# A change to a kernel

A Trainium2 kernel in raw Bass for eight cores. Each change is traced through the code before it is run; then its result is given, and at the end why.

## The inputs

From the reference program:

~~~python
D_MODEL = 1024
BATCH = 1
SEQ = 512
DEPTH = 2
DEC_BATCH = 1
DEC_SEQ = 64
PAST_LEN = 512
CHUNK = 64
N_A_LAYERS = DEPTH // 2
N_B_LAYERS = DEPTH - N_A_LAYERS
MLSTM_HEADS = 8
MLSTM_QK_DIM = D_MODEL // (2 * MLSTM_HEADS)
MLSTM_V_DIM = D_MODEL // MLSTM_HEADS
MLSTM_IN_WIDTH = 2 * MLSTM_HEADS * MLSTM_QK_DIM + MLSTM_HEADS * MLSTM_V_DIM + D_MODEL + 2 * MLSTM_HEADS
GATE_SOFTCAP = 15.0
SB_HEADS = 8
SB_HEAD_DIM = D_MODEL // SB_HEADS
SB_QUERY_BLOCK = 128
D_FF = 2816
CONV_WIDTH = 3
NORM_EPS = 1e-6
NEG_BIG = -1e30
kernel_name = "yoco_mlstm_stickbreaking_convffn_step"
_drawn_inputs = setup_inputs
def setup_inputs(seed: int = 0) -> dict:
    key = jax.random.key(seed)
    ks = jax.random.split(key, 24)
    f32 = jnp.float32
    D = D_MODEL
    def nrm(k, shape, scale):
        return jax.random.normal(k, shape, f32) * scale
    b_gates = jnp.concatenate([nrm(ks[10], (N_A_LAYERS, MLSTM_HEADS), 0.1),
                               3.0 + nrm(ks[11], (N_A_LAYERS, MLSTM_HEADS), 0.1)], axis=-1)
    return {
        'x_prompt': nrm(ks[0], (BATCH, SEQ, D), 1.0),
        'x_sample': nrm(ks[1], (DEC_BATCH, DEC_SEQ, D), 1.0),
        'cache_k': nrm(ks[2], (DEC_BATCH, PAST_LEN, SB_HEADS, SB_HEAD_DIM), 1.0),
        'cache_v': nrm(ks[3], (DEC_BATCH, PAST_LEN, SB_HEADS, SB_HEAD_DIM), 1.0),
        'state_mlstm_c': nrm(ks[4], (N_A_LAYERS, DEC_BATCH, MLSTM_HEADS, MLSTM_QK_DIM, MLSTM_V_DIM), 0.1),
        'state_mlstm_n': nrm(ks[5], (N_A_LAYERS, DEC_BATCH, MLSTM_HEADS, MLSTM_QK_DIM), 0.1),
        'state_mlstm_m': nrm(ks[6], (N_A_LAYERS, DEC_BATCH, MLSTM_HEADS), 0.5),
        'state_ffn_conv': nrm(ks[7], (DEPTH, DEC_BATCH, CONV_WIDTH - 1, D_FF), 1.0),
        'g_mix_norm': 1.0 + nrm(ks[8], (DEPTH, D), 0.02),
        'w_mlstm_in': nrm(ks[9], (N_A_LAYERS, D, MLSTM_IN_WIDTH), D ** -0.5),
        'b_mlstm_gates': b_gates,
        'g_mlstm_out': 1.0 + nrm(ks[12], (N_A_LAYERS, D), 0.02),
        'w_mlstm_out': nrm(ks[13], (N_A_LAYERS, D, D), D ** -0.5),
        'g_kv_norm': 1.0 + nrm(ks[14], (D,), 0.02),
        'w_kv': nrm(ks[15], (D, 2 * D), D ** -0.5),
        'w_sb_q': nrm(ks[16], (N_B_LAYERS, D, D), D ** -0.5),
        'w_sb_o': nrm(ks[17], (N_B_LAYERS, D, D), D ** -0.5),
        'g_ffn_norm': 1.0 + nrm(ks[18], (DEPTH, D), 0.02),
        'w_ffn_up': nrm(ks[19], (DEPTH, D, 2 * D_FF), D ** -0.5),
        'w_ffn_conv': nrm(ks[20], (DEPTH, CONV_WIDTH, D_FF), CONV_WIDTH ** -0.5),
        'b_ffn_conv': nrm(ks[21], (DEPTH, D_FF), 0.02),
        'w_ffn_down': nrm(ks[22], (DEPTH, D_FF, D), D_FF ** -0.5),
        'g_final': 1.0 + nrm(ks[23], (D,), 0.02),
    }
def setup_inputs(seed=0):
    import zlib
    import numpy as np
    out = dict(_drawn_inputs(seed))
    spreads = {}
    factors = {'state_mlstm_n': 64.0,
     'state_mlstm_m': 3.321,
     'g_mlstm_out': 4.769,
     'g_kv_norm': 8.239,
     'b_ffn_conv': 4.036,
     'g_final': 24.25,
     'cache_k': 10.779,
     'g_ffn_norm': 2.749}
    for name, (base, spread) in spreads.items():
        noise = np.random.default_rng([zlib.crc32(name.encode()), seed]).standard_normal(out[name].shape)
        drawn = base * np.exp(spread * noise) if base else spread * noise
        out[name] = __import__('jax').numpy.asarray(drawn.astype(out[name].dtype))
    for name, factor in factors.items():
        out[name] = (out[name] * factor).astype(out[name].dtype)
    return out
~~~

## The kernel

This version passes the check below. Parts that the changes do not touch are left out, as marked.

~~~python
import numpy as np
import concourse.bass as bass
import concourse.mybir as mybir
from contextlib import ExitStack
P = 128
D, KT = 1024, 8
NT, OLD = 512, 384
W = 128
TS, PAST = 64, 512
HEAD = 62
OWN = 65
SHARE = W - TS
H, PAIRS, DK, DV, DH = 8, 4, 64, 128, 128
DA = DV + 1
FF, FT = 2816, 22
# ... lines 16 to 20 left out
GROUPS, GH = 2, 4
# ... lines 22 to 24 left out
LAST = OLD
EXT = OLD + NT
RUNS = (("A", LAST), ("B", 0)) + tuple(("A", w) for w in WINDOWS) + (("A", LAST), ("B", 1))
FAST_RUNS = 2
C_MIXA, C_OUT, C_FFNA, C_KV, C_MIXB, C_FFNB = 0, 8, 16, 24, 32, 40
# ... lines 30 to 32 left out
OFF_K, OFF_V, OFF_Q, OFF_O, OFF_OUT = 0, 4, 12, 16, 24
OFF_FFN = 32
FG, LAG = FT // 2, 2
# ... lines 36 to 51 left out
OFF_VB, OFF_OB, OFF_FFNB = 0, 8, 16
NB = OFF_FFNB + len(FFN_BLOCKS)
NRAW, NSP = 14, 4
BANKS = 8
STAT_LAG = 2
# ... lines 57 to 71 left out
def ka_at(r):
    return OFF_KA + (H if paired(r) else 0)
# ... lines 74 to 79 left out
def plan():
    block, first, use, where, turns, release, fill = 0, {}, {}, [], [0] * BANKS, [], {}
    inside, nxt, held = 0, 0, ()
    for r, (kind, ws) in enumerate(RUNS):
        first[r] = block
        def new(*name, full=True):
            nonlocal nxt
            while nxt % BANKS in held:
                nxt += 1
            bank = nxt % BANKS
            assert (r,) + name not in use
            use[(r,) + name] = len(where)
            where.append((bank, turns[bank]))
            turns[bank] += 1
            nxt += 1
            if full:
                filled(*name)
            return bank
        def filled(*name):
            fill[use[(r,) + name]] = len(fill) + 1
        def ends(*name):
            release.append((True, use[(r,) + name]))
        def goes_on(n=1):
            nonlocal inside
            for _ in range(n):
                inside += 1
                release.append((False, inside))
        def four(*name):
            new(*name, full=False), goes_on(3), filled(*name), ends(*name)
# ... lines 109 to 127 stand in the diff
                goes_on(), filled("y", 0), goes_on(), new("yT", 0)
            else:
                goes_on(2), filled("y", 0)
            goes_on(), filled("y", 1), ends("y", 1)
            held = ()
        if kind == "A":
# ... lines 134 to 157 left out
            for j in range(len(NUM_HEADS)):
                new("num", j)
            four("o", 1)
            if r == 0:
# ... lines 162 to 171 stand in the diff
                new("ms", 2)
                four("qb", 1)
            else:
                new("yT", 1), new("ms", 2)
# ... lines 176 to 179 left out
        else:
# ... lines 181 to 183 left out
            for gs in (((0,), (1,)) if ws else ((0, 1),)):
# ... lines 185 to 189 left out
                if not ws:
                    four("va", 1)
                for g in gs:
                    for k in tiles:
# ... lines 194 to 203 stand in the diff
    first[len(RUNS)] = block
    return first, use, where, release, fill
# ... lines 206 to 216 stand in the diff
def split_order():
    out = {}
    for r in range(len(RUNS)):
        for o in range(FIRST[r + 1] - FIRST[r]):
# ... lines 221 to 223 left out
SPLIT = split_order()
# ... lines 225 to 227 left out
        self.stat, self.squares = {}, {}
# ... lines 229 to 233 left out
NORMS = Norms()
A_NO = {r: n for n, r in enumerate(r for r, (kind, _) in enumerate(RUNS) if kind == "A")}
B_NO = {r: n for n, r in enumerate(r for r, (kind, _) in enumerate(RUNS) if kind == "B")}
# ... lines 237 to 241 left out
class Steps:
    def __init__(self, eng, sem):
        self.eng, self.sem, self.n = eng, sem, 0
# ... lines 245 to 250 left out
    def wait(self, count):
        self.eng.wait_ge(self.sem, count)
def build(nc, A, O):
    ctx = ExitStack()
    with ctx:
        def sb(name, shape, dt=F32, scope=ctx):
            return scope.enter_context(nc.sbuf_tensor(name, shape, dt))
        def sem(name):
            return ctx.enter_context(nc.semaphore(name))
        wraw = sb("wraw", [P, NRAW, D])
        whi, wlo = sb("whi", [P, NSP, D], F32R), sb("wlo", [P, NSP, D], F32R)
        ident = sb("ident", [P, P])
# ... lines 263 to 266 left out
        out_half = sb("out_half", [P, KT])
# ... lines 268 to 291 left out
        sb("rest3", [P, 3 * KT * G_ROWS - H * DK], scope=mix)
        gcol = sb("gcol", [P, 6, H], scope=mix)
        hstat = sb("hstat", [P, 4, H], scope=mix)
# ... lines 295 to 304 stand in the diff
        sq0 = sb("sq0", [P, NSQ0, NT], scope=load)
        load.close()
        ktok = sb("ktok", [P, 4, H * DK], scope=load)
# ... lines 308 to 319 left out
        kwo = sb("kwo", [P, 3, H * DK], scope=gates)
        gates.close()
        load.close()
# ... lines 323 to 329 stand in the diff
        qb = sb("qb", [P, H, W], scope=att)
# ... lines 331 to 337 stand in the diff
        xf = sb("xf", [P, KT, 2, W], F32R, tail)
        tok, ytok = sb("tok", [P, 2, 512], scope=tail), sb("ytok", [P, D], scope=tail)
        acc, gel = sb("acc", [P, 2, 2, W], scope=tail), sb("gel", [P, 2, 2, W], scope=tail)
# ... lines 341 to 348 left out
        banks = ctx.enter_context(nc.psum_tensor("banks", [P, BANKS, 512], F32))
# ... lines 350 to 352 left out
        w_loaded = [sem(f"w_loaded{s}") for s in range(NRAW)]
        w_high, w_split, w_used = sem("w_high"), sem("w_split"), sem("w_used")
        out_full = sem("out_full")
        out_free = [sem(f"out_free{s}") for s in range(BANKS)]
        dve_done, act_done, pool_done = sem("dve_done"), sem("act_done"), sem("pool_done")
        consts_ready, psum_clear, warm_ready = sem("consts_ready"), sem("psum_clear"), sem("warm_ready")
        gain_loaded, half_loaded, half_high, w_halves = sem("gain_loaded"), sem("half_loaded"), sem("half_high"), sem("w_halves")
        par_loaded, win_loaded, gates_loaded = sem("par_loaded"), sem("win_loaded"), sem("gates_loaded")
        x_loaded = [sem(f"x_loaded{j}") for j in range(KT // 2)]
        x_first = sem("x_first")
        sq0_ready, sq0_used = sem("sq0_ready"), sem("sq0_used")
        gate_stored, dec_loaded, wb_loaded, dec_masked = sem("gate_stored"), sem("dec_loaded"), sem("wb_loaded"), sem("dec_masked")
        sq_ready, sq_used, rstd_raw = sem("sq_ready"), sem("sq_used"), sem("rstd_raw")
        x_high, x_split, rstd_ready = sem("x_high"), sem("x_split"), sem("rstd_ready")
        xq_ready, xk_high, xk_ready = sem("xq_ready"), sem("xk_high"), sem("xk_ready")
        xf_high, xf_ready, prev_ready = sem("xf_high"), sem("xf_ready"), sem("prev_ready")
        g_high, g_split = sem("g_high"), sem("g_split")
        gate_act, gate_dve = sem("gate_act"), sem("gate_dve")
# ... lines 371 to 377 stand in the diff
        spilled, spill_loaded = sem("spilled"), sem("spill_loaded")
        zc_ready, zc_log, sp_ready = sem("zc_ready"), sem("zc_log"), sem("sp_ready")
        prob_ready = sem("prob_ready")
        flag_ready, y_stat, y_raw, y_root = sem("flag_ready"), sem("y_stat"), sem("y_raw"), sem("y_root")
        y_ready = sem("y_ready")
        y_squared = sem("y_squared")
        y_stored, k_stored, tail_stored = sem("y_stored"), sem("k_stored"), sem("tail_stored")
        gbias_scaled, small_loaded, masks_loaded = sem("gbias_scaled"), sem("small_loaded"), sem("masks_loaded")
        q_cleared, gfin_loaded = sem("q_cleared"), sem("gfin_loaded")
        def fb(ap):
            return ap.bitcast(F32)
        def bank(u):
            return banks[:, WHERE[u][0], :]
        def full(eng, u):
            eng.wait_ge(out_full, FILL[u])
        def freed(ins, u):
            ins.then_inc(out_free[WHERE[u][0]], 1)
        def copied(eng, u):
            eng.wait_ge(out_free[WHERE[u][0]], WHERE[u][1] + 1)
        def multiplied(eng, b):
            ends, n = RELEASE[b]
# ... lines 399 to 402 left out
        def by_heads(ap, h=GH):
            return ap.rearrange("p (h q) -> p h q", h=h)
# ... lines 405 to 445 left out
        def _(dma):
            def load_blocks(r, start, end):
                for o in range(start, end):
# ... lines 449 to 453 left out
                    src, n = block_src(r, o)
                    dma.dma_start(wraw[:, b % NRAW, 0:n], src).then_inc(w_loaded[b % NRAW], 16)
            def run(r):
                kind, ws = RUNS[r]
                if kind == "A":
# ... lines 459 to 465 left out
                    def x_pair(j):
                        src = A["x_now"][j] if ws == LAST else A["x"][2 * j:2 * j + 2, :, ws:ws + NT].rearrange("k p t -> p k t")
# ... lines 468 to 496 left out
        def _(pe):
            mm = nc.tensor.matmul
            tr = nc.tensor.transpose
            def take(u):
                at, turn = WHERE[u]
                if turn:
                    pe.wait_ge(out_free[at], turn)
                return bank(u)
            def ready(b):
                if b in SPLIT:
                    pe.wait_ge(w_split, SPLIT[b] + 1)
# ... lines 508 to 512 left out
            def stats(r, k, first, end, column=False):
                s = NORMS.squares[r, k]
                out = bank(USE[r, "ms", k]) if first else take(USE[r, "ms", k])
                for m in range(first, end):
                    pe.wait_ge(sq_ready, KT * s + m + 1)
                    if column:
                        ins = mm(out[:, 0:1], sq[:, m % NSQ, :], mean_d[:, 0:1], start=(m == 0), stop=(m == KT - 1))
# ... lines 520 to 530 stand in the diff
                for t in range(tiles):
                    ins = tr(out[:, t * H:(t + 1) * H], rstd[0:H, t * P:(t + 1) * P], ident[0:H, 0:H])
                ins.then_inc(out_full, 1)
            def window_block(b, out, src, n, first=True, last=True, k0=0, wait=None):
                ready(b)
                for k in range(n):
                    if wait is not None:
                        wait(k0 + k)
# ... lines 539 to 546 stand in the diff
                    ins = window_block(b + j, out[:, j * W:(j + 1) * W], src, KT, wait=wait if j == 0 else None)
# ... lines 548 to 554 stand in the diff
                    for kk in range(2):
                        k = 2 * g + kk
                        if wait is not None:
                            wait(k)
                        hi, lo = halves(b + g, slice(kk * 512, (kk + 1) * 512))
                        mm(out, halves_of_x(k, 0), hi, start=(k == 0), stop=False)
# ... lines 561 to 566 stand in the diff
            def ffn(r, b0, k, y, begin=None):
                base = g_base(r)
                def up(g, j, out):
# ... lines 570 to 579 left out
                    ins.then_inc(out_full if j == 3 else w_used, 1)
                def transposed(g):
# ... lines 582 to 585 left out
                    ins.then_inc(out_full, 1)
# ... lines 587 to 598 left out
                for g in range(FG):
                    out = take(USE[r, "U", g])
# ... lines 601 to 608 stand in the diff
                    if g >= LAG:
                        for f in (2 * (g - LAG), 2 * (g - LAG) + 1):
# ... lines 611 to 621 left out
                ins.then_inc(out_full, 1)
# ... lines 623 to 633 left out
            def run_a(r, ws):
                b0, n = FIRST[r], A_NO[r]
# ... lines 636 to 724 left out
                for j, heads in enumerate(NUM_HEADS):
# ... lines 726 to 732 left out
                    ins.then_inc(out_full, 1)
                own_tokens(b0 + OFF_O + 4, USE[r, "o", 1])
                if r == 0:
                    pe.wait_ge(kw_ready, 2 * n + 2)
                    for i in range(PAIRS):
                        mm(take(USE[r, "state", i])[:, 0:2 * DA], kw_own[:, i * P:(i + 1) * P],
                           vaug[:, 3, 2 * i:2 * i + 2, :].rearrange("p e d -> p (e d)"), start=True, stop=True
                           ).then_inc(out_full, 1)
                for j in range(2):
                    out = take(USE[r, "hT", j])
                    pe.wait_ge(gated, 2 * n + j + 1)
                    for c in range(4):
# ... lines 745 to 754 stand in the diff
                    out = take(USE[r, "qb", 0])
                    for half in range(2):
                        for j in range(4):
# ... lines 758 to 765 left out
                            if half:
                                ins.then_inc(out_full if j == 3 else w_used, 1)
# ... lines 768 to 774 left out
                for c in range(2):
                    by_tokens(b0 + ka_at(r) + 4 * c, USE[r, "ka", c], lambda k, e: xk[:, k, e, :],
                              wait=None if c else (lambda k: pe.wait_ge(xk_ready, KT * n + k + 1)))
# ... lines 778 to 786 left out
            def run_b(r, general):
                b0, n, tiles = FIRST[r], B_NO[r], key_tiles(general)
# ... lines 789 to 812 left out
                def sums(g):
                    pe.wait_ge(sp_ready, zbase + (g + 1) * kts)
                    for k, tile in enumerate(tiles):
# ... lines 816 to 818 left out
                        for l in range(k, kts):
                            src, first_l = sp[:, slot(g, l), :], first_query(tiles[l])
# ... lines 821 to 856 left out
                else:
# ... lines 858 to 861 left out
                    values(r, b0 + OFF_VB, (1,))
                    sums(0)
                    sums(1)
# ... lines 865 to 878 stand in the diff
            pe.wait_ge(psum_clear, 1)
# ... lines 880 to 887 left out
        def _(act):
# ... lines 889 to 891 left out
            def split_until(end):
                while split_to[0] < end:
                    s = split_to[0]
                    c = SPLIT_BLOCKS[s]
                    if s == 0:
                        split_half(1)
                        continue
                    act.wait_ge(w_loaded[c % NRAW], 16 * (c // NRAW + 1))
                    if s >= NSP:
                        multiplied(act, SPLIT_BLOCKS[s - NSP])
                    a(whi[:, s % NSP, :], wraw[:, c % NRAW, :], ACT.Copy).then_inc(w_high, 1)
                    split_to[0] += 1
# ... lines 904 to 912 left out
            def square(s, m, src):
                if m >= NSQ:
                    act.wait_ge(sq_used, 7 * s + m - NSQ + 1)
                elif s and m == 0:
                    act.wait_ge(sq_used, 7 * s)
                a(sq[:, m % NSQ, :], src, ACT.Square).then_inc(sq_ready, 1)
            def inverse_root(u, width):
                act.preload_act_table_set(LN_EXP)
                full(act, u)
                own.link(a(nr[:, 0:width], bank(u)[:, 0:width], ACT.Ln, bias=eps[:, 0:1]))
# ... lines 923 to 928 stand in the diff
                for g in range(FG + 1):
                    ahead = s0 + splits_ahead_of(g)
                    end = s0 + FFN_SPLITS
# ... lines 932 to 942 left out
                    if g < FG:
                        u = USE[r, "U", g]
                        if g == 0:
                            act.wait_ge(rstd_ready, NORMS.stat[r, 1 - layer] + 1)
# ... lines 947 to 963 left out
            def run_a(r, ws):
                b0, n = FIRST[r], A_NO[r]
                s0 = SPLIT[b0]
                stat = [None] + [NORMS.squares[r, k] for k in (1, 2)]
# ... lines 968 to 1043 left out
                for j, heads in enumerate(NUM_HEADS):
                    u = USE[r, "num", j]
                    act.wait_ge(den_ready, len(NUM_HEADS) * n + j + 1)
                    for c, h in enumerate(heads):
                        ins = a(hsq[:, h, :], bank(u)[:, c * DA:c * DA + DV], ACT.Square, accum_out=hstat[:, 1, h:h + 1])
                    ins.then_inc(hsq_ready, 1)
# ... lines 1050 to 1063 stand in the diff
                    u = USE[r, "y", c]
                    full(act, u)
                    freed(a(ytok[:, c * 512:(c + 1) * 512], bank(u), ACT.Copy), u)
                    copied(act, USE[r, "yT", c])
                    if paired(r):
                        for m in range(4 * c, 4 * c + 4):
                            a(xq[:, m, :], x[:, m, :], ACT.Copy, scale=par[:, C_MIXB + m:C_MIXB + m + 1]).then_inc(xq_ready, 1)
                for m in range(KT):
                    square(stat[2], m, x[:, m, :])
                for m in range(KT):
                    a(xk[:, m, 0, :], x[:, m, :], ACT.Copy, scale=par[:, C_KV + m:C_KV + m + 1]).then_inc(xk_high, 1)
# ... lines 1075 to 1085 left out
                    values(r, r)
            def run_b(r, general):
# ... lines 1088 to 1094 stand in the diff
                    return GH * (W - first_query(tile))
                def softplus(g):
# ... lines 1097 to 1112 left out
                        t = zc[:, slot(g, k), 0:width(tile)]
                        a(t, t, ACT.Exp).then_inc(prob_ready, 1)
# ... lines 1115 to 1121 stand in the diff
                        softplus(g)
                        weights(g)
                        attended(g)
                else:
# ... lines 1126 to 1141 stand in the diff
                n = B_NO[r]
                act.preload_act_table_set(LN_EXP)
# ... lines 1144 to 1150 left out
                a(yst[:, 3:4], yst[:, 3:4], ACT.Exp, scale=-0.5).then_inc(y_raw, 1)
# ... lines 1152 to 1154 left out
                for c in range(2):
                    cols = slice(c * 512, (c + 1) * 512)
                    a(y2[:, cols], xy[:, cols], ACT.Copy, scale=yst[:, 4:5]).then_inc(y_ready, 1)
# ... lines 1158 to 1166 left out
        def _(dve):
# ... lines 1168 to 1170 left out
            def split_until(end):
                while split_to[0] < end:
                    s = split_to[0]
                    c = SPLIT_BLOCKS[s]
                    if s == 0:
                        split_half(1)
                        continue
                    dve.wait_ge(w_high, s + 1)
                    v.tensor_tensor(wlo[:, s % NSP, :], wraw[:, c % NRAW, :], fb(whi[:, s % NSP, :]), ALU.subtract
                                    ).then_inc(w_split, 1)
                    split_to[0] += 1
            def split_half(half):
# ... lines 1183 to 1188 left out
                v.tensor_tensor(wlo[:, 0, cols], wraw[:, 0, cols], fb(whi[:, 0, cols]), ALU.subtract).then_inc(w_halves, 1)
                if half:
                    dve.wait_ge(w_halves, 2)
# ... lines 1192 to 1200 stand in the diff
                dve.wait_ge(rstd_raw, s + 1)
                full(dve, u)
# ... lines 1203 to 1207 left out
                dve.wait_ge(rstd_ready, s + 1)
            def low_of_x(r, m, gain_):
# ... lines 1210 to 1215 stand in the diff
                tap = [par[:, taps + i * FT:taps + (i + 1) * FT] for i in range(2)]
                own.link(v.tensor_tensor(prev_taps[:, layer, :, 0], old[:, :, 1], tap[1], ALU.mult))
# ... lines 1218 to 1269 left out
            def run_a(r, ws):
                b0, n = FIRST[r], A_NO[r]
                s0 = SPLIT[b0]
                stat = [NORMS.stat[r, k] for k in range(3)]
# ... lines 1274 to 1386 left out
                def gate_heads(j):
                    copied(dve, USE[r, "o", j])
                    hs = slice(4 * j, 4 * j + 4)
# ... lines 1390 to 1394 left out
                for j, heads in enumerate(NUM_HEADS):
                    u = USE[r, "num", j]
                    full(dve, u)
                    hs = slice(heads[0], heads[-1] + 1)
# ... lines 1399 to 1406 left out
                v.scalar_tensor_tensor(out=hstat[:, 2, :], in0=hstat[:, 1, :], scalar=1.0 / DV, in1=hstat[:, 2, :], op0=ALU.mult,
                                       op1=ALU.add).then_inc(hvar_ready, 1)
                dve.wait_ge(inv_ready, n + 1)
                for j, heads in enumerate(NUM_HEADS):
                    u = USE[r, "num", j]
                    hs = slice(heads[0], heads[-1] + 1)
                    freed(v.tensor_tensor(hn[:, hs, :], heads_of(u, heads)[:, :, 0:DV],
                                          hstat[:, 3, hs].unsqueeze(2).broadcast_to([P, len(heads), DV]), ALU.mult), u)
# ... lines 1415 to 1426 stand in the diff
                        full(dve, u)
                        for e in range(2):
                            part = slice(e * DK, (e + 1) * DK)
                            ins = v.scalar_tensor_tensor(out=cst[part, i, :], in0=S[part, i, :],
                                                         scalar=wb[part, 2 * i + e, W - 1:W],
                                                         in1=bank(u)[part, e * DA:(e + 1) * DA], op0=ALU.mult, op1=ALU.add)
# ... lines 1433 to 1442 stand in the diff
                    u = USE[r, "yT", c]
                    full(dve, u)
                    t = x[:, 4 * c:4 * c + 4, :]
                    freed(v.tensor_tensor(t, by_heads(bank(u)), t, ALU.add), u)
                for m in range(KT):
                    dve.wait_ge(xk_high, KT * n + m + 1)
                    v.scalar_tensor_tensor(out=xk[:, m, 1, :], in0=x[:, m, :], scalar=par[:, C_KV + m:C_KV + m + 1],
                                           in1=fb(xk[:, m, 0, :]), op0=ALU.mult, op1=ALU.subtract).then_inc(xk_ready, 1)
# ... lines 1451 to 1473 left out
                if not paired(r):
# ... lines 1475 to 1477 left out
                    v.tensor_tensor(kT[:, :, :], kT[:, :, :], kc[:, :, :], ALU.add).then_inc(cache_added, 1)
                    for c in range(2):
                        copied(dve, USE[r, "va", c])
                    v.tensor_tensor(vv[:, :], vv[:, :], vc[:, :], ALU.add).then_inc(cache_added, 1)
# ... lines 1482 to 1488 stand in the diff
                    return GH * (W - first_query(tile))
                dve.wait_ge(masks_loaded, 2 * 16)
                def masked(g):
                    if general and g:
                        full(dve, USE[r, "av", g - 1])
                    for k, tile in enumerate(tiles):
# ... lines 1495 to 1501 left out
                        dve.sem_inc(out_free[WHERE[u][0]], 1)
                def softplus(g):
                    for k, tile in enumerate(tiles):
                        dve.wait_ge(zc_log, zb + g * kts + k + 1)
                        cols = slice(0, width(tile))
                        v.scalar_tensor_tensor(out=sp[:, slot(g, k), cols], in0=zc[:, slot(g, k), cols], scalar=0.0,
                                               in1=za[:, slot(g, k), cols], op0=ALU.max, op1=ALU.add).then_inc(sp_ready, 1)
                def weights(g):
                    for k, tile in enumerate(tiles):
                        u = USE[r, "sum", g, tile]
                        full(dve, u)
                        if not general:
                            q0 = first_query(tile)
                            at = slice(q0, q0 + W - TS)
                            v.tensor_reduce(reach[0:1, g, at], by_heads(bank(u)[0:1, 0:width(tile)])[:, :, 0:W - TS].rearrange(
# ... lines 1517 to 1544 stand in the diff
            def finish(r):
                n = B_NO[r]
                first, second = USE[r, "y", 0], USE[r, "y", 1]
                dve.wait_ge(y_squared, 2 * n + 1)
                v.tensor_scalar(yst[:, 2:3], yst[:, 0:1], 1.0 / D, EPS, ALU.mult, ALU.add).then_inc(y_stat, 1)
# ... lines 1550 to 1568 left out
        def _(pool):
# ... lines 1570 to 1582 left out
            def run_a(r, ws):
                n = A_NO[r]
                pool.wait_ge(x_loaded[KT // 2 - 1], 16 * (n + 1))
                pool.dma_start(rows[:, :, :], A["rows"][:, :, ws:ws + NT]).then_inc(rows_loaded, 16)
                pool.dma_start(c0[:, :, :], A["c0"]).then_inc(rows_loaded, 16)
                g.memset(vaug[:, :, :, DV:DA], 1.0).then_inc(ones_ready, 1)
# ... lines 1589 to 1592 left out
                for j, src in enumerate((gneg[:, OLD:NT], gwold[:, :])):
                    pool.dma_start(gate_rows[j].rearrange("o (h t) -> (o h) t", h=H), src).then_inc(gate_stored, 16)
                pool.wait_ge(gate_stored, 32 * (n + 1))
                pool.dma_start(dec[:, :, :].rearrange("p h t -> p (h t)"), gate_rows[0].broadcast_to([P, H * W])
# ... lines 1597 to 1603 stand in the diff
                pool.dma_start(vc[:, :], A["cache_v"][tile]).then_inc(cache_loaded, 16)
                if r == 0:
                    copied(pool, USE[r, "state", PAIRS - 1])
# ... lines 1607 to 1617 left out
            def last_gain():
                pool.dma_start(gfin[:, :], A["g_final"].broadcast_to([P, D])).then_inc(gfin_loaded, 16)
            def run_b(r, general):
# ... lines 1621 to 1628 left out
                else:
                    copied(pool, USE[r - 1, "qb", 1])
                    last_gain()
                    for c in range(2):
# ... lines 1633 to 1639 stand in the diff
                pool.wait_ge(tail_stored, 16 * (3 + n))
# ... lines 1641 to 1647 left out
def program(nc, shapes):
    A = {name: nc.dram_tensor("in_" + name, shape, F32, kind="ExternalInput").ap() for name, shape in shapes}
# ... lines 1650 to 1653 left out
def core_masks(core):
    ends = core_ends()
    sample = core == CORES - 1
    keys, queries = np.arange(P), np.arange(W)
    out = np.full((MASKS, P, W), NEG_BIG, np.float32)
    before = keys[:, None] < queries[None, :]
# ... lines 1660 to 1680 left out
def core_rows(core):
    ends = core_ends()
# ... lines 1683 to 1705 left out
def kernel(x_prompt, x_sample, cache_k, cache_v, state_mlstm_c, state_mlstm_n, state_mlstm_m, state_ffn_conv,
# ... lines 1707 to 1717 left out
    def columns(w):
        k, n = w.shape
        return np.ascontiguousarray(w.reshape(k // P, P, n // P, P).transpose(2, 1, 0, 3).reshape(n // P, P, k))
    def wide(w):
        k, n = w.shape
        return np.ascontiguousarray(w.reshape(k // (2 * P), 2, P, n // 512, 512).transpose(3, 0, 2, 1, 4)
                                    .reshape(n // 512 * (k // (2 * P)), P, 1024))
# ... lines 1725 to 1734 left out
    gate_bias[G_LI:G_LI + H, 0], gate_bias[G_LF:G_LF + H, 0] = b_mlstm_gates[0, :H], b_mlstm_gates[0, H:]
# ... lines 1736 to 1745 stand in the diff
    maps = []
    for core in range(CORES):
        sample = core == CORES - 1
        stream = np.zeros((EXT, D), np.float32)
# ... lines 1750 to 1800 left out
~~~

## The check

Each version is built for the chip and then run in the instruction-level simulator with its race detector on. The run must end, and the outputs must be finite and agree with the reference within bounds. A version can fail by a data race, a semaphore race, a deadlock, NaN or inf, wrong values, a read of memory that it has not written, or a refusal by the build. The simulator fills memory that was never written with NaN and refuses most reads of bytes that still belong to an earlier tile.

## Change 1, to the kernel above

~~~diff
--- before.py
+++ after.py
@@ -109,19 +109,23 @@
         def values():
             for c in range(2):
                 four("va", c)
+        def projected():
+            four("proj", 0)
+            new("proj", 1, full=False), goes_on(2), new("projT", 0), goes_on(), filled("proj", 1), ends("proj", 1)
         def ffn(k):
             nonlocal held
             y = (new("y", 0, full=False), new("y", 1, full=False))
-            held = y + (where[use[r, "ms", k]][0],)
+            held = y
             for g in range(FG):
                 new("U", g, full=False)
                 goes_on()
                 if g == 0:
-                    filled("ms", k)
-                    held = y
+                    new("projT", 1), goes_on(2), new("ms", k)
                 elif g <= LAG:
-                    new("T", g - 1)
-                goes_on(2), filled("U", g), ends("U", g)
+                    new("T", g - 1), goes_on(2)
+                else:
+                    goes_on(2)
+                filled("U", g), ends("U", g)
                 if g >= LAG:
                     goes_on(), new("T", g), goes_on()
             if kind == "A":
@@ -162,10 +166,7 @@
                 for i in range(PAIRS):
                     new("state", i)
             new("hT", 0), new("hT", 1)
-            for m in range(KT):
-                new("out", m), ends("out", m)
-                if m == STAT_LAG:
-                    new("ms", 1, full=False)
+            projected()
             ffn(1)
             if paired(r):
                 new("qb", 0, full=False), new("yT", 1), goes_on(3), filled("qb", 0), ends("qb", 0)
@@ -194,10 +195,7 @@
                         new("sum", g, k)
                 for g in gs:
                     new("av", g)
-            for m in range(KT):
-                new("ob", m), ends("ob", m)
-                if m == STAT_LAG:
-                    new("ms", 0, full=False)
+            projected()
             ffn(0)
         block = len(release)
         assert block - first[r] == blocks_of(r)
@@ -206,11 +204,11 @@
 FIRST, USE, WHERE, RELEASE, FILL = plan()
 def splits(r, o):
     if RUNS[r][0] == "A":
-        if OFF_K <= o < OFF_OUT or o >= ka_at(r):
+        if OFF_K <= o < OFF_FFN or o >= ka_at(r):
             return True
         at = o - OFF_FFN
     else:
-        if o < OFF_OB:
+        if o < OFF_FFNB:
             return True
         at = o - OFF_FFNB
     return 0 <= at < len(FFN_BLOCKS) and ffn_block_splits(FFN_BLOCKS[at])
@@ -295,10 +293,11 @@
         stream = ExitStack()
         xhl = sb("xhl", [P, 4, KT, 2, W], F32R, stream)
         stream.close()
-        tg, hn, hx = (sb("tg", [P, H, W], scope=stream), sb("hn", [P, H, DV], scope=stream), sb("hx", [P, KT, W], scope=stream))
+        tg, hn = sb("tg", [P, H, W], scope=stream), sb("hn", [P, H, DV], scope=stream)
         qw, sdec = sb("qw", [P, PAIRS, 2, W], scope=stream), sb("sdec", [P, H, W], scope=stream)
         S = sb("S", [P, PAIRS, DA], scope=stream)
-        sb("rest", [P, KT * 2 * NT - 5 * H * W - PAIRS * DA], scope=stream)
+        hx = sb("hx", [P, KT, 2, W], F32R, stream)
+        sb("rest", [P, KT * 2 * NT - 6 * H * W - PAIRS * DA], scope=stream)
         hsq = sq
         load = ExitStack()
         xraw = sb("xraw", [P, KT, NT], scope=load)
@@ -323,7 +322,10 @@
         stream.close()
         mix.close()
         late = ExitStack()
-        xq = sb("xq", [P, KT, W], scope=late)
+        queries = ExitStack()
+        xq = sb("xq", [P, KT, W], scope=queries)
+        queries.close()
+        ah_lo = sb("ah_lo", [P, KT, W], F32R, late)
         kT, vv = sb("kT", [P, H, W], scope=late), sb("vv", [P, D], scope=late)
         kc, vc = sb("kc", [P, H, W], scope=late), sb("vc", [P, D], scope=late)
         att = ExitStack()
@@ -331,7 +333,7 @@
         KTS = len(key_tiles(True))
         zc, za = sb("zc", [P, KTS, GN], scope=att), sb("za", [P, KTS, GN], scope=att)
         sp = za
-        ah = sb("ah", [P, H, W], scope=att)
+        ah = sb("ah", [P, H, W], F32R, att)
         kg, vg = sb("kg", [P, EARLIER, H, W], scope=att), sb("vg", [P, EARLIER, D], scope=att)
         att.close()
         tail = ExitStack()
@@ -371,7 +373,7 @@
         rows_loaded, ones_ready = sem("rows_loaded"), sem("ones_ready")
         kw_ready, dec_shift, dec_ready, qw_ready = sem("kw_ready"), sem("dec_shift"), sem("dec_ready"), sem("qw_ready")
         den_ready, hsq_ready, hvar_ready, inv_ready = sem("den_ready"), sem("hsq_ready"), sem("hvar_ready"), sem("inv_ready")
-        tanh_ready, gated = sem("tanh_ready"), sem("gated")
+        gated, hx_high, hx_ready, ah_high = sem("gated"), sem("hx_high"), sem("hx_ready"), sem("ah_high")
         conv_ready, gelu_ready, hid_ready = sem("conv_ready"), sem("gelu_ready"), sem("hid_ready")
         f_high, f_split, rows_taken = sem("f_high"), sem("f_split"), sem("rows_taken")
         cache_loaded, cache_added = sem("cache_loaded"), sem("cache_added")
@@ -520,11 +522,6 @@
                     else:
                         ins = mm(out[:, 0:W], mean_d[:, :], sq[:, m % NSQ, :], start=(m == 0), stop=(m == KT - 1))
                     ins.then_inc(out_full if m == KT - 1 else sq_used, 1)
-            def lagging_stats(r, k, m):
-                if m >= STAT_LAG:
-                    stats(r, k, m - STAT_LAG, m - STAT_LAG + 1, True)
-            def last_stats(r, k):
-                stats(r, k, KT - STAT_LAG, KT, True)
             def roots_by_tokens(u, stat, tiles):
                 out = take(u)
                 pe.wait_ge(rstd_ready, stat + 1)
@@ -539,8 +536,6 @@
                     ins = mm(out, wraw[:, b % NRAW, k * P:(k + 1) * P], src[:, k0 + k, :],
                              start=(first and k == 0), stop=(last and k == n - 1))
                 return ins
-            def whole_block(b, u, src, wait=None):
-                window_block(b, take(u)[:, 0:W], src, KT, wait=wait).then_inc(out_full, 1)
             def four_blocks(b, u, src, wait=None, behind_first=None):
                 out = take(u)
                 for j in range(4):
@@ -548,7 +543,7 @@
                     ins.then_inc(out_full if j == 3 else w_used, 1)
                     if j == 0 and behind_first is not None:
                         behind_first()
-            def by_tokens(b, u, halves_of_x, wait=None):
+            def by_tokens(b, u, halves_of_x, wait=None, behind_second=None):
                 out = take(u)
                 for g in range(4):
                     ready(b + g)
@@ -561,6 +556,17 @@
                         mm(out, halves_of_x(k, 0), lo, start=False, stop=False)
                         ins = mm(out, halves_of_x(k, 1), hi, start=False, stop=(k == KT - 1))
                     ins.then_inc(out_full if g == 3 else w_used, 1)
+                    if g == 1 and behind_second is not None:
+                        behind_second()
+            def projected(r, b, halves_of_x, wait):
+                by_tokens(b, USE[r, "proj", 0], halves_of_x, wait)
+                by_tokens(b + 4, USE[r, "proj", 1], halves_of_x, behind_second=lambda: projection_turned(r, 0))
+            def projection_turned(r, c):
+                copied(pe, USE[r, "proj", c])
+                out = take(USE[r, "projT", c])
+                for j in range(4):
+                    ins = tr(out[:, j * W:(j + 1) * W], ytok[:, (4 * c + j) * P:(4 * c + j + 1) * P], ident[:, :])
+                ins.then_inc(out_full, 1)
             def values(r, b, parts=(0, 1)):
                 for c in parts:
                     by_tokens(b + 4 * c, USE[r, "va", c], lambda k, e: xk[:, k, e, :])
@@ -601,8 +607,10 @@
                     for j in range(4):
                         up(g, j, out)
                         if j == 0 and g == 0:
-                            last_stats(r, k)
-                        elif j == 0 and g <= LAG:
+                            projection_turned(r, 1)
+                        elif j == 2 and g == 0:
+                            stats(r, k, 0, KT, True)
+                        elif j == 0 and 0 < g <= LAG:
                             transposed(g - 1)
                         elif j == 1 and g == LAG and begin is not None:
                             begin()
@@ -745,10 +753,7 @@
                         h = 4 * j + c
                         ins = tr(out[:, c * W:(c + 1) * W], hn[:, h, :], ident[:, :])
                     ins.then_inc(out_full, 1)
-                for m in range(KT):
-                    whole_block(b0 + OFF_OUT + m, USE[r, "out", m], hx,
-                                wait=(lambda k: copied(pe, USE[r, "hT", k // 4])) if m == 0 else None)
-                    lagging_stats(r, 1, m)
+                projected(r, b0 + OFF_OUT, lambda k, e: hx[:, k, e, :], lambda k: pe.wait_ge(hx_ready, KT * n + k + 1))
                 y = [take(USE[r, "y", c]) for c in range(2)]
                 ffn(r, b0 + OFF_FFN, 1, y)
                 if paired(r):
@@ -865,14 +870,11 @@
                     values_there()
                     attend(0)
                     attend(1)
-                for m in range(KT):
-                    whole_block(b0 + OFF_OB + m, USE[r, "ob", m], ah,
-                                wait=(lambda k: copied(pe, USE[r, "av", k // GH])) if m == 0 else None)
-                    lagging_stats(r, 0, m)
+                projected(r, b0 + OFF_OB, lambda k, e: (ah_lo if e else ah)[:, k, :], lambda k: copied(pe, USE[r, "av", k // GH]))
                 y = [take(USE[r, "y", c]) for c in range(2)]
                 def x_added():
                     for m in range(KT):
-                        copied(pe, USE[r, "ob", m])
+                        copied(pe, USE[r, "projT", m // 4])
                         mm(y[m // 4][:, (m % 4) * P:(m % 4 + 1) * P], x[:, m, :], ident[:, :], start=(m % 4 == 0), stop=False)
                 ffn(r, b0 + OFF_FFNB, 0, y, x_added)
             pe.wait_ge(warm_ready, 1)
@@ -923,6 +925,20 @@
                 a(nr[:, 0:width], nr[:, 0:width], ACT.Exp, scale=-0.5).then_inc(rstd_raw, 1)
             def high_of_x(r, m, gain_):
                 a(xf[:, m, 0, :], x[:, m, :], ACT.Copy, scale=par[:, gain_ + m:gain_ + m + 1]).then_inc(xf_high, 1)
+            def residual(r, so, s1, gain_, squares):
+                split_until(so + 6)
+                for c in range(2):
+                    u = USE[r, "proj", c]
+                    if c:
+                        split_until(s1 + 3)
+                    full(act, u)
+                    freed(a(ytok[:, c * 512:(c + 1) * 512], bank(u), ACT.Copy), u)
+                    split_until(s1 + 4 if c else so + H)
+                    copied(act, USE[r, "projT", c])
+                    for m in range(4 * c, 4 * c + 4):
+                        high_of_x(r, m, gain_)
+                    for m in range(4 * c, 4 * c + 4):
+                        square(squares, m, x[:, m, :])
             def ffn(r, layer, s0, b0):
                 base = g_base(r)
                 bias = C_CONV + layer * 4 * FT + 3 * FT
@@ -1050,14 +1066,18 @@
                 act.wait_ge(hvar_ready, n + 1)
                 own.link(a(hstat[:, 2, :], hstat[:, 2, :], ACT.Ln))
                 a(hstat[:, 3, :], hstat[:, 2, :], ACT.Exp, scale=-0.5).then_inc(inv_ready, 1)
+                split_until(s0 + 26)
                 output_gate(1)
                 act.preload_act_table_set(LN_EXP)
                 s1 = SPLIT[b0 + OFF_FFN]
-                for m in range(KT):
-                    split_until(s1 + min(m + 1, NSP))
-                    copied(act, USE[r, "out", m])
-                    high_of_x(r, m, C_FFNA)
-                    square(stat[1], m, x[:, m, :])
+                so = SPLIT[b0 + OFF_OUT]
+                split_until(so + 4)
+                for j in range(2):
+                    full(act, USE[r, "hT", j])
+                    for k in range(4 * j, 4 * j + 4):
+                        a(hx[:, k, 0, :], bank(USE[r, "hT", j])[:, (k % 4) * W:(k % 4 + 1) * W], ACT.Copy, scale=out_half[:, k:k + 1]
+                          ).then_inc(hx_high, 1)
+                residual(r, so, s1, C_FFNA, stat[1])
                 inverse_root(USE[r, "ms", 1], 1)
                 ffn(r, 0, s1, b0 + OFF_FFN)
                 for c in range(2):
@@ -1088,7 +1108,8 @@
                 n, tiles = B_NO[r], key_tiles(general)
                 kts, zb = len(tiles), z_base(r)
                 act.preload_act_table_set(LN_EXP)
-                split_until(SPLIT[FIRST[r] + OFF_VB] + H)
+                so = SPLIT[FIRST[r] + OFF_OB]
+                split_until(so)
                 def slot(g, k):
                     return k if general else g * kts + k
                 def width(tile):
@@ -1115,7 +1136,7 @@
                 def attended(g):
                     u = USE[r, "av", g]
                     full(act, u)
-                    freed(a(ah[:, g * GH:(g + 1) * GH, :], by_heads(bank(u)), ACT.Copy), u)
+                    a(ah[:, g * GH:(g + 1) * GH, :], by_heads(bank(u)), ACT.Copy).then_inc(ah_high, 1)
                 if general:
                     values(r, r - 1)
                     for g in range(GROUPS):
@@ -1126,16 +1147,14 @@
                     softplus(0)
                     softplus(1)
                     values(r, r - 1)
+                    split_until(so + 2)
                     weights(0)
                     weights(1)
+                    split_until(so + 3)
                     attended(0)
                     attended(1)
                 s1 = SPLIT[FIRST[r] + OFF_FFNB]
-                for m in range(KT):
-                    split_until(s1 + min(m + 1, NSP))
-                    copied(act, USE[r, "ob", m])
-                    high_of_x(r, m, C_FFNB)
-                    square(NORMS.squares[r, 0], m, x[:, m, :])
+                residual(r, so, s1, C_FFNB, NORMS.squares[r, 0])
                 inverse_root(USE[r, "ms", 0], 1)
                 ffn(r, 1, s1, FIRST[r] + OFF_FFNB)
             def finish(r):
@@ -1192,9 +1211,6 @@
                     dve.sem_inc(w_split, 1)
             def spread_roots(h, first=0):
                 return rstd[:, first:first + W].unsqueeze(1).broadcast_to([P, h, W])
-            def add_to(u, dst):
-                full(dve, u)
-                freed(v.tensor_tensor(dst, bank(u)[:, 0:W], dst, ALU.add), u)
             def refine(s, u, width):
                 t = rstd_t[:, 0:width]
                 r_ = nr[:, 0:width]
@@ -1210,6 +1226,16 @@
                 dve.wait_ge(xf_high, KT * r + m + 1)
                 v.scalar_tensor_tensor(out=xf[:, m, 1, :], in0=x[:, m, :], scalar=par[:, gain_ + m:gain_ + m + 1],
                                        in1=fb(xf[:, m, 0, :]), op0=ALU.mult, op1=ALU.subtract).then_inc(xf_ready, 1)
+            def residual(r, so, s1, gain_):
+                split_until(so + H)
+                for c in range(2):
+                    u = USE[r, "projT", c]
+                    full(dve, u)
+                    t = x[:, 4 * c:4 * c + 4, :]
+                    freed(v.tensor_tensor(t, by_heads(bank(u)), t, ALU.add), u)
+                    for m in range(4 * c, 4 * c + 4):
+                        low_of_x(r, m, gain_)
+                    split_until(s1 + 3 + c)
             def taps_of_cache(layer):
                 taps, at = C_CONV + layer * 4 * FT, C_PREV + layer * 2 * FT
                 old = par[:, at:at + 2 * FT].rearrange("p (f i) -> p f i", i=2)
@@ -1415,12 +1441,21 @@
                 for j, heads in enumerate(NUM_HEADS):
                     copied(dve, USE[r, "num", j])
                 gate_heads(0)
+                split_until(s0 + 26)
                 gate_heads(1)
+                so = SPLIT[b0 + OFF_OUT]
+                split_until(so + 4)
                 for j in range(2):
                     u = USE[r, "hT", j]
-                    full(dve, u)
-                    freed(v.tensor_tensor(hx[:, 4 * j:4 * j + 4, :], by_heads(bank(u)),
-                                          out_half[:, 4 * j:4 * j + 4].unsqueeze(2).broadcast_to([P, 4, W]), ALU.mult), u)
+                    for k in range(4 * j, 4 * j + 4):
+                        dve.wait_ge(hx_high, KT * n + k + 1)
+                        ins = v.scalar_tensor_tensor(out=hx[:, k, 1, :], in0=bank(u)[:, (k % 4) * W:(k % 4 + 1) * W],
+                                                     scalar=out_half[:, k:k + 1], in1=fb(hx[:, k, 0, :]), op0=ALU.mult,
+                                                     op1=ALU.subtract)
+                        ins.then_inc(hx_ready, 1)
+                    dve.wait_ge(hx_ready, KT * n + 4 * j + 4)
+                    dve.sem_inc(out_free[WHERE[u][0]], 1)
+                split_until(so + 6)
                 if r == 0:
                     for i in range(PAIRS):
                         u = USE[r, "state", i]
@@ -1433,10 +1468,7 @@
                         freed(ins, u)
                 dve.wait_ge(win_loaded, 16 * (n + 1))
                 s1 = SPLIT[b0 + OFF_FFN]
-                for m in range(KT):
-                    split_until(s1 + min(m, NSP))
-                    add_to(USE[r, "out", m], x[:, m, :])
-                    low_of_x(r, m, C_FFNA)
+                residual(r, so, s1, C_FFNA)
                 refine(stat[1], USE[r, "ms", 1], 1)
                 ffn(r, 0, ws == LAST, s1, b0 + OFF_FFN)
                 for c in range(2):
@@ -1482,7 +1514,8 @@
             def run_b(r, general):
                 n, tiles = B_NO[r], key_tiles(general)
                 kts, zb = len(tiles), z_base(r)
-                split_until(SPLIT[FIRST[r] + OFF_VB] + H)
+                so = SPLIT[FIRST[r] + OFF_OB]
+                split_until(so)
                 def slot(g, k):
                     return k if general else g * kts + k
                 def width(tile):
@@ -1517,28 +1550,35 @@
                                 "p h q -> p q h"), AX.X, ALU.max)
                         cols = slice(0, width(tile))
                         freed(v.tensor_tensor(zc[:, slot(g, k), cols], bank(u)[:, cols], zc[:, slot(g, k), cols], ALU.add), u)
+                def low_of_attended(g):
+                    u = USE[r, "av", g]
+                    dve.wait_ge(ah_high, GROUPS * n + g + 1)
+                    hs = slice(g * GH, (g + 1) * GH)
+                    freed(v.tensor_tensor(ah_lo[:, hs, :], by_heads(bank(u)), fb(ah[:, hs, :]), ALU.subtract), u)
                 if general:
                     for g in range(GROUPS):
                         masked(g)
                         softplus(g)
                         weights(g)
+                        low_of_attended(g)
                 else:
                     masked(0)
                     masked(1)
                     softplus(0)
                     softplus(1)
+                    split_until(so + 2)
                     weights(0)
                     weights(1)
+                    split_until(so + 3)
+                    low_of_attended(0)
+                    low_of_attended(1)
                     copied(dve, USE[r, "sum", 1, MASK_LAST])
                     own.link(v.tensor_tensor(reach[0:1, 0, :], reach[0:1, 0, :], reach[0:1, 1, :], ALU.max))
                     own.link(v.tensor_tensor(reach[0:1, 0, :], reach[0:1, 0, :], slack[0:1, :], ALU.add))
                     own.link(v.tensor_reduce(reach_h[0:1, 0:1], reach[0:1, 0, :], AX.X, ALU.max))
                     v.tensor_scalar(flag[0:1, 0:1], reach_h[0:1, 0:1], -REACH, None, ALU.is_gt).then_inc(flag_ready, 1)
                 s1 = SPLIT[FIRST[r] + OFF_FFNB]
-                for m in range(KT):
-                    split_until(s1 + min(m, NSP))
-                    add_to(USE[r, "ob", m], x[:, m, :])
-                    low_of_x(r, m, C_FFNB)
+                residual(r, so, s1, C_FFNB)
                 refine(NORMS.stat[r, 0], USE[r, "ms", 0], 1)
                 ffn(r, 1, True, s1, FIRST[r] + OFF_FFNB)
                 dve.wait_ge(gfin_loaded, 16 * (n + 1))
@@ -1597,7 +1637,7 @@
                                ).then_inc(dec_loaded, 16)
                 pool.dma_start(wb[:, :, :].rearrange("p h t -> p (h t)"), gate_rows[1].broadcast_to([P, H * W])
                                ).then_inc(wb_loaded, 16)
-                copied(pool, USE[r, "out", KT - 1])
+                copied(pool, USE[r, "projT", 1])
                 tile = EARLIER if ws == LAST else WINDOWS.index(ws)
                 pool.wait_ge(conv_ready, g_base(r) + FG)
                 pool.dma_start(kc[:, :, :], A["cache_k"][tile]).then_inc(cache_loaded, 16)
@@ -1633,7 +1673,7 @@
                         copied(pool, USE[r, "va", c])
                     pool.dma_start(O["v"], vv[:, :]).then_inc(k_stored, 16)
                 if general:
-                    copied(pool, USE[r, "ob", KT - 1])
+                    copied(pool, USE[r, "projT", 1])
                     last_gain()
                 pool.wait_ge(rows_taken, 2 * FG * (n + 1))
                 pool.dma_start(O["conv"], conv_rows[:, :, :, :]).then_inc(tail_stored, 16)
@@ -1736,10 +1776,10 @@
     shared = {
         "wk": wide(w_k), "wq": wide(w_q), "wo": wide(w_o), "wv": wide(w_v),
         "wg": np.ascontiguousarray(w_g.reshape(KT, P, G_ROWS).transpose(1, 0, 2).reshape(P, KT * G_ROWS)),
-        "wout": columns(w_mlstm_out[0]),
+        "wout": wide(w_mlstm_out[0]),
         **{f"up{n}": wide(pairs(w_ffn_up[n])) for n in range(2)},
         **{f"down{n}": np.ascontiguousarray(w_ffn_down[n].reshape(FT, P, D)) for n in range(2)},
-        "wka": wide(w_kv[:, :D]), "wva": wide(w_kv[:, D:]), "wqb": columns(w_sb_q[0]), "wob": columns(w_sb_o[0]),
+        "wka": wide(w_kv[:, :D]), "wva": wide(w_kv[:, D:]), "wqb": columns(w_sb_q[0]), "wob": wide(w_sb_o[0]),
         "gbias": gate_bias, "g_final": np.ascontiguousarray(g_final.reshape(1, D)),
     }
     ends = core_ends()
~~~

### Trace

1. Hunks in order.
- The plan gains `projected()`; `ffn` takes `projT 1` and `ms` inside g = 0. `out` and `ob` go.
- `splits` now covers the wout and wob blocks.
- `hx` doubles to [P, KT, 2, W] F32R behind `S`. `ah_lo` shares bytes with `xq`. `ah` becomes F32R.
- Semaphores `hx_high`, `hx_ready`, `ah_high` are added; `tanh_ready` goes.
- PE: `projected`, `projection_turned`, and stats moved into g = 0.
- ACT and DVE: `residual`, the hx halves, the ah halves, and new split targets.
- Pool waits follow `projT 1`. Host: wout and wob become `wide`.

2. Does the plan match the PE order? `four("proj", 0)` is four blocks. For proj 1, `goes_on(2), new("projT", 0), goes_on(), filled, ends` gives two `w_used`, one `out_full`, one `w_used`, one `out_full`. In `by_tokens`, `behind_second` runs after g = 1, so it agrees: eight blocks. In ffn g = 0 the plan has U, one block, projT 1, two blocks, ms, U filled. PE calls `projection_turned(r, 1)` after j = 0 and `stats` after j = 2. It agrees.

3. Are the weights right? `wide` of 1024 x 1024 gives 2 x 4 = 8 blocks of [P, 1024], the old count and shape. Block 4c+g holds k = 2g, 2g+1 for columns 512c onward, which `by_tokens` reads as `kk*512`. proj c is tokens by 512 columns. The transposes place chunk 4c+j in columns j*W, and DVE adds them to `x[:, 4c:4c+4, :]`. Values are right.

4. Bank rotation: with proj 0 in bank a, the order is a, a+1, projT 0 in a+2, y in a+3 and a+4, U0 a+5, projT 1 a+6, ms a+7. U1 returns to a, which ACT freed; T0 returns to a+1. In run 0, a+2 to a+5 last held the four states, freed by DVE after `split_until(so + 6)`. ACT reaches that target before `full(proj 0)`, needing only blocks so and so+1. No cycle.

5. Can the split ring lock in `residual`? NSP is 4. Splits so+4 and so+5 need blocks so and so+1 from proj 0. so+6 and so+7 follow the ACT copy of proj 0 and need so+2 and so+3, already done. PE's proj 1 g = 0 and 1 need only up to so+5. projT 0 follows the proj 0 copy. Then s1 to s1+2 need so+4 to so+6, which PE reaches without ACT's later work; s1+3 needs the end of proj 1. DVE takes the same targets. It closes.

6. Does `square` block, now that stats come late? The old code used `hsq = sq` with `hsq[:, h, :]` for heads 0 to 7, so `sq` has at least eight slots and `m >= NSQ` is never taken within one statistic. The blocks of `up` are `wide`, so j = 0 and 1 should need k = 0 to 3 and j = 2 needs k = 4 and 5; the body of `up` is left out. projT 1 comes after j = 0, so the layout permits progress.

7. run_b: splits so and so+1 need blocks VB4 and VB5 of the values, and PE runs `values(..., (1,))` before `sums`. `split_until(so + 3)` needs VB6. ACT writes ah and increments `ah_high`; DVE waits `GROUPS * n + g + 1`, subtracts, and frees av. PE waits `copied(av, k // GH)`, so ah and ah_lo are both written first. ACT writes av g whole before DVE reads that bank: one ordered handoff.

8. Is `ytok` written over live data? With five KT*W-sized buffers, late takes 5120 words, then xf 2048 and tok 1024, so ytok is words 8192 to 9215 of the region shared with mix. The mix buffers before `stream` are left out, so the position relative to `hx` (about stream words 4610 to 6660) and `S` cannot be summed. In run_b `ah` lies behind zc and za, and `full(proj 0)` follows every PE read of them, as matmuls complete in order. The stream total stays 8192 words. `hx` may cover the last xhl quarter, but its writes follow `full(hT)`, hence o 1. No failure is shown.

9. The hx halves. ACT, for each j, issues four reads of one bank: `a(hx[:, k, 0, :], bank(USE[r, "hT", j])[...])`, each with `then_inc(hx_high, 1)`. DVE does `dve.wait_ge(hx_high, KT * n + k + 1)` and then reads `in0=bank(u)[:, (k % 4) * W:...]`, the same bank.

10. Run n = 0, j = 0. ACT k = 0 ends and hx_high = 1. DVE k = 0 starts on columns 0 to 127 of hT 0. ACT has no wait before k = 1 and reads columns 128 to 255 of that bank on all 128 partitions. k = 1 and 2 repeat this. At k = 3 the next ACT read needs `full(act, hT 1)`, another bank. At j = 1, k = 4 to 6 pair the same way.

11. Does any line order ACT k+1 against DVE k? ACT never waits on `hx_ready`; only PE and DVE do. `out_free` is raised after all four. So nothing does. The Trainium skill's PSUM page says two engines on one bank and quadrant at once raise a collision, ScalarE read with VectorE read included, at disjoint columns too, and the hardware does not arbitrate. The bytes themselves are only read, so this is a bank conflict and not an overwrite.

12. Other new accesses: the hx low has one PSUM input, with `hx` and `out_half` in SBUF, so it is legal. `dve.wait_ge(hx_ready, ...)` precedes `sem_inc`, so the free is ordered after both engines' reads. The ACT proj copy and the DVE projT add use different banks. ah_lo over xq follows the qb matmuls.

13. Weighing: counts, splits, values and deadlocks close. The layout of ytok stays unseen. One place remains unordered on the printed lines: ACT and DVE reading the hT banks together, six times per run. Whether the detector counts two reads is the main doubt. The forecast is a PSUM bank conflict in the first run_a.

Verdict before the run: it fails with a data race (chance of passing: 45 in 100).

### Result

The version failed with a data race.

~~~text
PsumBankConflict: PSUM bank conflict (core 0): DVE READ(banks) and the earlier Activation READ(banks) both use PSUM bank 2, partitions 0-31, and nothing orders them: the earlier instruction is Activation instruction #94 and engine DVE is only synchronized with Activation instructions through #91.
Prior Instruction I-12060 : ACT Activation out=[dt.float32r@hx_set+768:[[2048, 128], [1, 128]]] in=[dt.float32@banks_set+1408:[[4096, 128], [1, 128]], 0, dt.float32@out_half_set+3:[[8, 128], [1, 1]], 0] func=ActivationFunctionType.Copy  update:S[hx_high]++1
Current Instruction I-16488 : DVE TensorScalarPtr wait:S[hx_high]>=1 out=[dt.float32r@hx_set+128:[[2048, 128], [1, 128]]] in=[dt.float32@banks_set+1024:[[4096, 128], [1, 128]], dt.float32@out_half_set:[[8, 128], [1, 1]], dt.float32@hx_set:[[2048, 128], [1, 128]]] op0=AluOpType.mult reverse0=False op1=AluOpType.subtract reverse1=False apply_transpose=False is_tensor_scalar_addr=False is_scalar_tensor_tensor=True is_tensor_tensor_scan=False negate_second_output=False  update:S[hx_ready]++1
~~~

## Trying a fix

Step 11 found it. DVE's k = 0 low (`banks` offset 1024, bank 2) waits `hx_high` >= 1, Activation #91; Activation #94 is k = 3, offset 1408. DVE must follow all four highs; waiting there adds no reverse wait on ACT.

~~~diff
--- before.py
+++ after.py
@@ -1448,6 +1448,6 @@
                 for j in range(2):
                     u = USE[r, "hT", j]
+                    dve.wait_ge(hx_high, KT * n + 4 * j + 4)
                     for k in range(4 * j, 4 * j + 4):
-                        dve.wait_ge(hx_high, KT * n + k + 1)
                         ins = v.scalar_tensor_tensor(out=hx[:, k, 1, :], in0=bank(u)[:, (k % 4) * W:(k % 4 + 1) * W],
                                                      scalar=out_half[:, k:k + 1], in1=fb(hx[:, k, 0, :]), op0=ALU.mult,
~~~

ACT reads all of one hT bank before DVE touches it, and its next four reads use the other bank. ACT never waits on `hx_ready` there, so no cycle appears, and counts stay equal. The attended halves already have this order. The remaining risk is a hidden fault: `ytok` and `xf` are written earlier than before, and their overlap with `hx` or `S` rests on left-out sizes. That keeps the chance moderate. Chance of passing: 66 in 100.

The patched version passed the check.

The pass confirms that waiting for all four Copies of an hT bank orders the two engines; the patched version was not run on a chip. It is a cure that gives up only the overlap of ACT's highs with DVE's lows of one bank. "its next four reads use the other bank" holds after hT 0; after hT 1, ACT's next PSUM read is proj 0. Of "`ytok` and `xf` are written earlier than before" only the part on `ytok` holds: the first write of `xf` used to follow `out 0`, one projection block, and now follows `projT 0`, which comes behind six.

## Why change 1 failed

The rule is the message's, and the Trainium skill's PSUM page agrees: two engines on one bank and quadrant collide, ScalarE read with VectorE read included, even at disjoint columns. Before the change only DVE read the hT banks, one instruction per bank behind `full(dve, u)`. Colliding readers mostly get wrong data and the run ends with status 1004, so a run on a chip would go wrong if the reads overlap (not run).

The trace in hindsight. The forecast was right, and by the reported cause: steps 10 and 11 decided it.

Step 13's "six times per run" counts only neighbouring trips. Each bank has 3 + 2 + 1 = 6 unordered pairs, so two banks give 12.

Step 8's "hx may cover the last xhl quarter" is short: quarters are 2048 words, and `hx`, at about words 4610 to 6660, touches the third (4096 to 6143) and the fourth. Step 7's "ACT writes av g whole" is a slip: ACT reads the av bank, in one instruction, and writes `ah`. The handoff it describes is ordered all the same, because DVE waits for `ah_high` before its own read.

The result settles step 13's doubt whether two reads count. Step 6 rested on the left-out body of `up` and step 8 on left-out buffers; the patched version's pass shows no fault there in the simulator.

To carry over. When a change gives ScalarE and VectorE column slices of one PSUM bank in turn, check that every access of the one is ordered, one way or the other, against every access of the other to that bank on the same 32-partition quadrant, not only against the one to its own slice; two reads count. Where the first engine runs on without waiting, as here, the second engine's wait has to cover the first's last access to the bank.
